# A change to a kernel

A Trainium2 kernel in Tile for eight cores. Each change is traced through the code before it is run; then its result is given, and at the end why.

## The inputs

From the reference program:

~~~python
D_MODEL = 1024
BATCH = 1
SEQ = 256
DEPTH = 2
D_RNN = D_MODEL
RG_HEADS = 4
RG_BLOCK = D_RNN // RG_HEADS
RG_CONV_WIDTH = 4
RG_C = 8.0
D_CONV = D_MODEL
CONV_KERNEL = 31
D_FF = D_MODEL * 7 // 2
N_EXPERTS = 8
TOP_K = 2
D_FF_EXPERT = D_MODEL * 7 // 2
RMS_EPS = 1e-6
LN_EPS = 1e-5
kernel_name = "hybrid_rglru_conformer_moe_trunk"
_drawn_inputs = setup_float32
def setup_float32(seed: int = 0) -> dict:
    key = jax.random.key(0)
    ks = jax.random.split(key, 32)
    f32 = jnp.float32
    n_even = (DEPTH + 1) // 2
    n_odd = DEPTH // 2
    def nrm(k, shape, fan_in):
        return jax.random.normal(k, shape, f32) * (fan_in ** -0.5)
    def small(k, shape, scale=0.02):
        return jax.random.normal(k, shape, f32) * scale
    u = jax.random.uniform(ks[11], (n_even, D_RNN), f32, minval=0.9, maxval=0.999)
    rec_lambda = jnp.log(u) - jnp.log1p(-u)
    return {
        "x": jax.random.normal(ks[0], (BATCH, SEQ, D_MODEL), f32),
        "norm_mix": 1.0 + small(ks[1], (DEPTH, D_MODEL)),
        "norm_ffn": 1.0 + small(ks[2], (DEPTH, D_MODEL)),
        "norm_out": 1.0 + small(ks[3], (D_MODEL,)),
        "rec_w_in": nrm(ks[4], (n_even, D_MODEL, 2 * D_RNN), D_MODEL),
        "rec_conv_w": nrm(ks[5], (n_even, RG_CONV_WIDTH, D_RNN), RG_CONV_WIDTH),
        "rec_conv_b": small(ks[6], (n_even, D_RNN)),
        "rec_gate_a_w": nrm(ks[7], (n_even, RG_HEADS, RG_BLOCK, RG_BLOCK), RG_BLOCK),
        "rec_gate_a_b": small(ks[8], (n_even, RG_HEADS, RG_BLOCK)),
        "rec_gate_x_w": nrm(ks[9], (n_even, RG_HEADS, RG_BLOCK, RG_BLOCK), RG_BLOCK),
        "rec_gate_x_b": small(ks[10], (n_even, RG_HEADS, RG_BLOCK)),
        "rec_lambda": rec_lambda,
        "rec_w_out": nrm(ks[12], (n_even, D_RNN, D_MODEL), D_RNN),
        "ffn_w_gate_up": nrm(ks[13], (n_even, D_MODEL, 2 * D_FF), D_MODEL),
        "ffn_w_down": nrm(ks[14], (n_even, D_FF, D_MODEL), D_FF),
        "cnv_w_pw1": nrm(ks[15], (n_odd, D_MODEL, 2 * D_CONV), D_MODEL),
        "cnv_b_pw1": small(ks[16], (n_odd, 2 * D_CONV)),
        "cnv_dw_w": nrm(ks[17], (n_odd, CONV_KERNEL, D_CONV), CONV_KERNEL),
        "cnv_dw_b": small(ks[18], (n_odd, D_CONV)),
        "cnv_ln_g": 1.0 + small(ks[19], (n_odd, D_CONV)),
        "cnv_ln_b": small(ks[20], (n_odd, D_CONV)),
        "cnv_w_pw2": nrm(ks[21], (n_odd, D_CONV, D_MODEL), D_CONV),
        "cnv_b_pw2": small(ks[22], (n_odd, D_MODEL)),
        "moe_router": nrm(ks[23], (n_odd, D_MODEL, N_EXPERTS), D_MODEL),
        "moe_w_gate_up": nrm(ks[24], (n_odd, N_EXPERTS, D_MODEL, 2 * D_FF_EXPERT), D_MODEL),
        "moe_w_down": nrm(ks[25], (n_odd, N_EXPERTS, D_FF_EXPERT, D_MODEL), D_FF_EXPERT),
    }
def setup_float32(seed=0):
    import zlib
    import numpy as np
    out = dict(_drawn_inputs(seed))
    spreads = {}
    factors = {'norm_out': 27.07,
     'rec_gate_a_b': 8.0,
     'rec_gate_x_b': 8.0,
     'cnv_ln_b': 2.967,
     'cnv_b_pw1': 3.46,
     'cnv_dw_b': 2.718,
     'cnv_ln_g': 2.818}
    for name, (base, spread) in spreads.items():
        noise = np.random.default_rng([zlib.crc32(name.encode()), seed]).standard_normal(out[name].shape)
        drawn = base * np.exp(spread * noise) if base else spread * noise
        out[name] = __import__('jax').numpy.asarray(drawn.astype(out[name].dtype))
    for name, factor in factors.items():
        out[name] = (out[name] * factor).astype(out[name].dtype)
    return out
def setup_inputs():
    return {k: jnp.asarray(v).astype(jnp.bfloat16) for k, v in setup_float32(0).items()}
~~~

## The kernel

This version passes the check below. Parts that the changes do not touch are left out, as marked.

~~~python
import concourse.bass as bass
import concourse.tile as tile
from concourse import mybir, masks
BF = mybir.dt.bfloat16
FH = mybir.dt.float16
F32 = mybir.dt.float32
U32 = mybir.dt.uint32
I32 = mybir.dt.int32
A = mybir.AluOpType
ACT = mybir.ActivationFunctionType
ET = mybir.EngineType
PSUM = bass.MemoryType.PSUM
EIGHT = ("core_a", "core_b", "hbm")
HEAD = ("core_a", "core_b")
GROUPS = [list(range(8))]
P = 128
T = 256
CAP = 128
CAPS = (64, 72, 80, 88, 96, 104, 112, 120, 128)
FE = 3584
RMS_EPS = 1e-6
LN_EPS = 1e-5
def input_shard_spec():
    return {
        "rec_gate_a_w": (None, HEAD, None, "hbm"),
# ... lines 26 to 37 left out
    }
def kernel(tc, ins, outs):
    with tc.manual_schedule(engines={ET.PE, ET.DVE, ET.Activation, ET.Pool, ET.SP}):
        body(tc, ins, outs)
def body(tc, ins, outs):
    nc = tc.nc
    out = outs[0]
    V, G, S, PE, SP = nc.vector, nc.gpsimd, nc.scalar, nc.tensor, nc.sync
    def exchange(dst, src, repeat=None, rearrange=None):
        with tc.collective(replica_groups=GROUPS, shared_outs=[dst], sems=1) as cc:
            (recv,) = cc.sems
            inc = cc.remote_dma_broadcast_einops(dst, src, remote_sem=recv, repeat=repeat, rearrange=rearrange)
            cc.wait_inc(recv, inc, acquire=[dst])
    def exchange_stats(dst, src, sdst, ssrc):
        with tc.collective(replica_groups=GROUPS, shared_outs=[dst, sdst], sems=2) as cc:
            r0, r1 = cc.sems
            i0 = cc.remote_dma_broadcast_einops(dst, src, remote_sem=r0, repeat="R p f -> S p R f")
            i1 = cc.remote_dma_broadcast_einops(sdst, ssrc(), remote_sem=r1, repeat="R p f -> S p R f")
            cc.wait_inc(r0, i0, acquire=[dst])
            cc.wait_inc(r1, i1, acquire=[sdst])
    def load(out, in_, after=None):
        d = SP.dma_start(out=out, in_=in_)
        if after is not None:
            tc.add_manual_dep(d.ins, after.ins.name, mybir.DependencyInfo(mybir.DependencyClass.Sync, mybir.DependencyReason.DATA), reason="pace")
        return d
    with (
        tc.tile_pool(name="persist", bufs=1) as pool,
        tc.tile_pool(name="work", bufs=1) as work,
        tc.tile_pool(name="region", bufs=1) as region,
        tc.tile_pool(name="psum", bufs=1, space=PSUM) as psum,
    ):
        def ps(tag, dt=F32, n=512):
            return psum.tile([P, n], dt, name="ps_" + tag, tag=tag)
        def at(offset, shape, dt, name):
            return region.tile(shape, dt, name=name, tag=name, offset=offset)
        def slot(tag, shape, dt, name):
            return work.tile(shape, dt, name=name, tag=tag)
        xs = slot("slot0", [P, 2, 1024], BF, "xs")
        for k in range(2):
            load(xs[:, k, :], ins["x"][0, k * P:(k + 1) * P, :])
# ... lines 78 to 81 left out
        S.dma_start(out=rown[:], in_=ins["norm_mix"].rearrange("l (k p) -> (l k) p", p=P))
        ident = work.tile([P, P], BF, name="ident")
# ... lines 84 to 111 left out
        rt = work.tile([P, 8], BF, name="rt")
# ... lines 113 to 123 left out
        def load_bulk(n, after=None):
            for _ in range(n):
                kind, b, h, q = bulk.pop(0)
                if kind == "g":
                    if gu[b] is None:
                        gu[b] = pool.tile([P, 8, 2, 512], BF, name="gu%d" % b) if b < 6 else at(0, [P, 8, 2, 512], BF, "gu6")
                    load(gu[b][:, 2 * q:2 * q + 2, h, :], gsrc[:, 2 * q:2 * q + 2, h, b * 512:b * 512 + 512], after)
                else:
                    if wd[b] is None:
                        wd[b] = at((24576, 32768, 40960, 49152, 57344, 65536, 16384)[b], [P, 4, 1024], BF, "wd%d" % b)
                    load(wd[b][:, q, :], dsrc[:, 4 * b + q, :], after)
                after = None
        load_bulk(2)
        onesb = work.tile([P, P], BF, name="onesb")
        V.memset(onesb[:], 1.0)
        onesf = work.tile([P, P], F32, name="onesf")
        V.memset(onesf[:], 1.0)
        pw = ps("f")
        for _ in range(11):
            PE.matmul(pw[:, 0:P], lhsT=onesb[:], rhs=onesb[:], start=True, stop=True)
        mhalf = work.tile([P, 2], F32, name="mhalf")
        V.memset(mhalf[:], -0.5)
        identh = work.tile([P, P], FH, name="identh")
        V.tensor_copy(identh[:], ident[:])
        identf = work.tile([P, P], F32, name="identf")
        V.tensor_copy(identf[:], ident[:])
        ident4 = at(24064, [P, P], BF, "ident4")
        V.tensor_scalar(ident4[:], ident[:], 4.0, None, A.mult)
        upper = work.tile([P, P], BF, name="upper")
        G.affine_select(out=upper[:], in_=onesb[:], pattern=[[1, P]], compare_op=A.is_gt, fill=0.0, base=0, channel_multiplier=-1)
        iota = work.tile([P, CAP], FH, name="iota")
        G.iota(iota[:], [[1, CAP]], base=0, channel_multiplier=0, allow_small_or_imprecise_dtypes=True)
        G.dma_start(out=rowb[2:33, :], in_=ins["cnv_dw_w"][0])
# ... lines 157 to 159 left out
        limits = work.tile([1, len(CAPS)], F32, name="limits")
        for i, c in enumerate(CAPS):
            V.memset(limits[:, i:i + 1], float(c))
        invh = work.tile([P, P], FH, name="invh")
        V.memset(invh[:], 1.0 / 1024)
        invb = work.tile([P, P], BF, name="invb")
        V.memset(invb[:], 1.0 / 1024)
        fill = work.tile([P, T], BF, name="fill")
        V.memset(fill[:], 0.5)
        def warm(n, src=None, tag="f"):
            pw = ps(tag)
            src = fill[:] if src is None else src
            for _ in range(n):
                PE.matmul(pw[:, 0:T], lhsT=onesb[:] if src.dtype == BF else identh[:], rhs=src, start=True, stop=True)
        def rstd(dst, src, n, eps):
            V.tensor_scalar(dst, src, 1.0 / n, eps, A.mult, A.add)
            np_, w = dst.shape
            G.tensor_tensor(dst, dst, mhalf[:np_, :w], A.pow)
        def spread_diag(r2):
            dd = slot("dd", [P, 2, P], F32, "dd")
            for t in range(2):
                V.tensor_scalar(dd[:, t, :], identf[:], r2[:, t:t + 1], None, A.mult)
            return dd
        def spread(r2, name, o=None, dd=None):
            if dd is None:
                dd = spread_diag(r2)
            pb = ps("m")
            for t in range(2):
                PE.matmul(pb[:, t * P:t * P + P], lhsT=onesf[:], rhs=dd[:, t, :], start=True, stop=True)
            if o is None:
                return pb
            rb = at(o, [P, T], F32, "rb" + name)
            S.copy(rb[:], pb[:, 0:T])
            return (pb, rb) if name == "b" else rb
        veca = work.tile([P, 29], F32, name="veca")
        pv = ps("y0", BF, 1024)
        ss = work.tile([P, 2], F32, name="ss")
        rs = work.tile([P, 2], F32, name="rs")
        col = work.tile([P, 12], F32, name="col")
        junk = slot("slot4", [P, 2, 1024], BF, "junk")
        for t in range(2):
            S.activation(junk[:, t, :], xs[:, t, :], ACT.Square, accum_out=ss[:, t:t + 1])
        xT = slot("slot3", [P, 8, T], FH, "xT")
        pxs = [ps("g", BF, 1024), ps("u", BF, 1024)]
        for t in range(2):
            for k in range(8):
                PE.transpose(pxs[k // 4][:, (k % 4) * T + t * P:(k % 4) * T + t * P + P], xs[:, t, k * P:k * P + P], ident[:])
            if t == 0:
                PE.transpose(pv[:, 0:16], rown[:], ident[:16, :16])
                V.tensor_copy(veca[:, 13:29], pv[:, 0:16])
                for _ in range(4):
                    PE.matmul(pw[:, 0:P], lhsT=onesb[:], rhs=onesb[:], start=True, stop=True)
        pv1 = ps("y1", BF, 1024)
        def gain(k):
            src = pxs[k // 4][:, (k % 4) * T:(k % 4) * T + T]
            if k >= 4:
                S.activation(xT[:, k, :], src, ACT.Copy, scale=veca[:, 13 + k:14 + k])
            else:
                V.tensor_scalar(xT[:, k, :], src, veca[:, 13 + k:14 + k], None, A.mult)
        for k in range(8):
            gain(k)
            if k == 1:
                rstd(rs[:], ss[:], 1024, RMS_EPS)
        px0, px1, py = ps("g2"), ps("u2"), ps("f")
        for k in (0, 4, 1, 5, 2, 6, 3, 7):
            if k == 1:
                PE.transpose(pv1[:, 0:13], rowa[:], ident[:13, :13])
            PE.matmul(px0[:, 0:T], lhsT=wx[:, k, 0:P], rhs=xT[:, k, :], start=(k == 0), stop=(k == 7))
            PE.matmul(px1[:, 0:T], lhsT=wx[:, k, P:T], rhs=xT[:, k, :], start=(k == 0), stop=(k == 7))
        V.tensor_copy(veca[:, 0:13], pv1[:, 0:13])
        V.scalar_tensor_tensor(col[:, 0:1], veca[:, 12:13], -1.0, veca[:, 12:13], A.mult, A.min)
        dgr = at(38912, [P, 8, P], BF, "dgr")
# ... lines 232 to 290 left out
        V.tensor_tensor(yh[:], hs[:], ge2[:], A.mult)
        S.activation(col[:, 7:8], col[:, 0:1], ACT.Silu)
        yg = slot("slot2", [P, 8, T], FH, "yg")
        exchange(yg[:], yh[:], repeat="R p f -> S p R f")
        vecb = work.tile([P, 68], F32, name="vecb")
        pv2 = ps("m", BF, 1024)
# ... lines 297 to 299 left out
        hg = work.tile([P, 1], F32, name="hg")
        V.tensor_scalar(hg[:], vecb[:, 1:2], 0.5, None, A.mult)
        dgc = at(49152, [P, 31, P], BF, "dgc")
        def taps(a, b):
            for j in range(a, b):
                m = V.tensor_scalar(dgc[:, j, :], ident[:], vecb[:, 2 + j:3 + j], 0.5, A.mult, A.mult)
            return m
        m_p1 = taps(0, 3)
        taps(3, 11)
        wh = work.tile([P, 8], F32, name="wh")
# ... lines 310 to 312 left out
        for t in range(2):
            PE.matmul(ph[:, t * P:t * P + P], lhsT=xo[:, t, :], rhs=ident4[:], start=(t == 0), stop=False)
        for k in range(8):
            m = PE.matmul(ph[:, 0:T], lhsT=wout[:, k, :], rhs=yg[:, k, :], start=False, stop=(k == 7))
            if k == 0:
                m_e1 = m
        h1b = at(65536 + 6720, [P, T], FH, "h1b")
        S.activation(h1b[:], ph[:, 0:T], ACT.Copy, scale=0.25)
        h1g = slot("slot0", [P, 8, T], FH, "h1g")
        sg1 = work.tile([P, 8, 2], F32, name="sg1")
        sg2 = work.tile([P, 8, 2], F32, name="sg2")
        pace = []
        def token_squares(src, name):
            def make():
                sq = at(66560 if name == "1" else 67584, [P, T], BF, "sq" + name)
                S.activation(sq[:], src, ACT.Square)
                pst = ps("y0")
                for t in range(2):
                    PE.matmul(pst[:, t:t + 1], lhsT=sq[:, t * P:t * P + P], rhs=onesb[:, 0:1], start=True, stop=True)
                st = work.tile([P, 2], F32, name="st" + name)
                pace.append(V.tensor_copy(st[:], pst[:, 0:2]))
                return st[:]
            return make
        exchange_stats(h1g[:], h1b[:], sg1[:], token_squares(h1b[:], "1"))
        pw1 = at(57344, [P, 2, 8, P], BF, "pw1")
        psrc = ins["cnv_w_pw1"][0].rearrange("(k p) n -> p k n", p=P)
        fdn = at(40960, [P, 4, 1024], BF, "fdn")
# ... lines 340 to 344 left out
        def token_rstd(sg, name):
            r2 = work.tile([P, 2], F32, name="r2" + name)
            V.tensor_reduce(r2[:], sg[:].rearrange("p r t -> p t r"), mybir.AxisListType.X, A.add)
            rstd(r2[:], r2[:], 1024, RMS_EPS)
            return r2
        hn = slot("slot3", [P, 8, T], FH, "hn")
        for k in range(8):
            V.tensor_scalar(hn[:, k, :], h1g[:, k, :], vecb[:, 34 + k:35 + k], None, A.mult)
        r1 = token_rstd(sg1, "a")
        load(fdn[:, 2, :], fdsrc[:, 2, :], after=pace[0])
        load(fdn[0:64, 3, :], ins["ffn_w_down"][0, 384:448, :])
        load(pw1[:, 1], psrc[:, :, bass.ds(pid * P + 1024, P)])
        load(pw1[:, 0], psrc[:, :, bass.ds(pid * P, P)])
        pw2 = at(0, [P, 8, P], BF, "pw2")
        load(pw2[:], ins["cnv_w_pw2"][0].rearrange("(k p) n -> p k n", p=P)[:, :, bass.ds(pid * P, P)])
        g4 = at(22528, [4, T], BF, "g4")
        load(g4[:], ins["norm_out"].rearrange("(j f) -> j f", j=4))
        load_bulk(10)
        pf = [ps("g"), ps("g2"), ps("u"), ps("u2")]
        for i in range(4):
            for k in range(8):
                if i < 3:
                    for h in range(2):
                        PE.matmul(pf[i][:, h * T:h * T + T], lhsT=fgu[:, k, h, i * P:i * P + P], rhs=hn[:, k, :],
                                  start=(k == 0 and h == 0), stop=(k == 7 and h == 1))
                else:
                    for h in range(2):
                        PE.matmul(pf[3][64 * h:64 * h + 64, 0:T], lhsT=fgu[:, k, h, 384:448], rhs=hn[:, k, :], start=(k == 0), stop=(k == 7))
            if i == 0:
                rb1 = spread(r1, "a", 65536)
        taps(19, 23)
        blk = work.tile([P, P], F32, name="blk")
        b32 = work.tile([P, 32], F32, name="b32")
        V.tensor_reduce(b32[:], identf[:].rearrange("p (i c) -> p c i", i=4), mybir.AxisListType.X, A.add)
        V.tensor_scalar(blk[:].rearrange("p (j c) -> p j c", j=4), b32[:].unsqueeze(1).to_broadcast([P, 4, 32]), 1.0 / 1024, None, A.mult)
        fold = work.tile([P, 48], FH, name="fold")
        V.memset(fold[:], 0.0)
        comb = work.tile([P, 136], FH, name="comb")
        V.memset(comb[:], 0.0)
        with nc.allow_low_precision("exact: zeros and ones"):
            V.tensor_reduce(fold[:, 16:32], identf[:].rearrange("p (r c) -> p c r", r=8), mybir.AxisListType.X, A.add)
        V.tensor_copy(comb[:, 0:128].rearrange("p (t e) -> p t e", e=8)[:, :, 7], fold[:, 16:32])
        actf = at(61440, [P, 4, T], FH, "actf")
        gs = slot("slot5", [P, 4, T], F32, "gs")
        us = slot("slot2", [P, 4, T], F32, "us")
        for i in range(4):
            m = P if i < 3 else 64
            V.tensor_tensor(gs[0:m, i, :], pf[i][0:m, 0:T], rb1[0:m, :], A.mult)
            S.activation(gs[0:m, i, :], gs[0:m, i, :], ACT.Silu)
            usl = pf[i][:, T:2 * T] if i < 3 else pf[3][64:P, 0:T]
            V.tensor_tensor(us[0:m, i, :], usl, rb1[P - m:P, :], A.mult)
            V.tensor_tensor(actf[0:m, i, :], us[0:m, i, :], gs[0:m, i, :], A.mult)
        part = slot("slot4", [P, 8, T], FH, "part")
        pd = [ps("y0"), ps("y1"), ps("g"), ps("g2"), ps("u")]
        fdv = fdn[:].rearrange("p i (m q) -> p i q m", q=8)
        def fdown(q, i):
            m = P if i < 3 else 64
            bk = q // 2 if q < 7 else 4
            w = 2 if bk < 3 else 1
            PE.matmul(pd[bk][:, (q % w) * T:(q % w) * T + T], lhsT=fdv[0:m, i, q], rhs=actf[0:m, i, :],
                      start=(i == 0 and q % w == 0), stop=(i == 3 and q % w == w - 1))
# ... lines 406 to 416 left out
        for bk in range(3):
            o = part[:, 2 * bk:2 * bk + 2, :].rearrange("p a b -> p (a b)")
            if bk == 1:
                V.tensor_copy(o, pd[bk][:])
            else:
                S.copy(o, pd[bk][:])
        V.tensor_copy(part[:, 6, :], pd[3][:, 0:T])
        m_p3 = S.copy(part[:, 7, :], pd[4][:, 0:T])
        prt = slot("slot1", [P, 8, T], FH, "prt")
        with tc.collective(replica_groups=GROUPS, shared_outs=[prt[:]], sems=4) as cc:
            incs = [sum(cc.remote_dma_broadcast_einops(prt[:, q, :], part[:, q, :], remote_sem=cc.sems[i], rearrange="R (S t) f -> S (R t) f")
                        for q in (2 * i, 2 * i + 1)) for i in range(4)]
            for i in range(4):
                cc.wait_inc(cc.sems[i], incs[i], acquire=[prt[:, 2 * i:2 * i + 2, :]])
        s4 = at(70208, [4, 4, 32], BF, "s4")
        V.tensor_copy(s4[:], ident[0:4, 0:4].unsqueeze(2).to_broadcast([4, 4, 32]))
        pgg = ps("y0")
        PE.matmul(pgg[:, 0:T], lhsT=s4[:].rearrange("p a b -> p (a b)"), rhs=g4[:], start=True, stop=True)
        gfo = work.tile([P, T], BF, name="gfo")
        S.copy(gfo[:], pgg[:, 0:T])
        ph2 = ps("m")
        PE.matmul(ph2[:, 0:T], lhsT=identh[:], rhs=h1b[:], start=True, stop=False)
        for q in range(8):
            if q == 6:
                warm(5, part[:, 7, :])
            PE.matmul(ph2[:, 0:T], lhsT=comb[:, 7 - q:135 - q], rhs=prt[:, q, :], start=False, stop=(q == 7))
        h2b = at(65536 + 7232, [P, T], FH, "h2b")
        V.tensor_copy(h2b[:], ph2[:, 0:T])
        h2g = slot("slot2", [P, 8, T], FH, "h2g")
        exchange_stats(h2g[:], h2b[:], sg2[:], token_squares(ph2[:, 0:T], "2"))
        load_bulk(1, after=m_p3)
        warm(13, h2b[:])
        hn2 = slot("slot3", [P, 8, T], FH, "hn2")
        for k in range(8):
            if k == 1:
                r2 = token_rstd(sg2, "b")
            if k in (2, 4, 6):
                S.activation(hn2[:, k, :], h2g[:, k, :], ACT.Copy, scale=veca[:, 21 + k:22 + k])
            else:
                V.tensor_scalar(hn2[:, k, :], h2g[:, k, :], veca[:, 21 + k:22 + k], None, A.mult)
        dd2 = spread_diag(r2)
        load_bulk(12, after=pace[1])
        pvg, pvv = ps("g"), ps("u")
        for k in range(8):
            PE.matmul(pvg[:, 0:T], lhsT=pw1[:, 1, k, :], rhs=hn2[:, k, :], start=(k == 0), stop=(k == 7))
        def pvv_part(ks):
            for k in ks:
                PE.matmul(pvv[:, 0:T], lhsT=pw1[:, 0, k, :], rhs=hn2[:, k, :], start=(k == 0), stop=(k == 7))
        pvs = at(65536, [P, T], F32, "pvs")
        S.copy(pvs[:], pvg[:, 0:T])
        pvv_part(range(0, 3))
        pb2, rb2 = spread(r2, "b", 66560 + 2048, dd2)
        pvv_part(range(3, 8))
        warm(8)
        tg = at(66560, [P, T], F32, "tg")
        V.tensor_tensor(tg[:], pvs[:], pb2[:, 0:T], A.mult)
        S.activation(tg[:], tg[:], ACT.Tanh, scale=0.5, bias=hg[:])
        tv = slot("slot1", [P, T], F32, "tv")
        V.tensor_tensor(tv[:], pvv[:, 0:T], rb2[:], A.mult)
        V.tensor_scalar(tv[:], tv[:], vecb[:, 0:1], None, A.add)
        up = at(65536 + 4096, [P, 30 + T], FH, "up")
        V.memset(up[:, 0:30], 0.0)
        V.scalar_tensor_tensor(up[:, 30:], tg[:], 1.0, tv[:], A.add, A.mult)
        pcv = ps("y0")
        for j in range(23):
            PE.matmul(pcv[:, 0:T], lhsT=dgc[:, j, :], rhs=up[:, j:j + T], start=(j == 0), stop=False)
        cacc = [at(65536 + 2048 * (1 - i), [P, T], FH, "cacc%d" % i) for i in range(2)]
        for i in range(8):
            tap, acc = up[:, 23 + i:23 + i + T], cacc[i % 2][:]
            if i < 2:
                V.tensor_scalar(acc, tap, wh[:, i:i + 1], None, A.mult)
            else:
                V.scalar_tensor_tensor(acc, tap, wh[:, i:i + 1], acc, A.mult, A.add)
        for i in range(2):
            PE.matmul(pcv[:, 0:T], lhsT=identh[:], rhs=cacc[i][:], start=False, stop=(i == 1))
        uc = at(65024, [P, T], FH, "uc")
        m_uc = S.activation(uc[:], pcv[:, 0:T], ACT.Identity, bias=vecb[:, 33:34])
        ut = work.tile([P, 8, 32], FH, name="ut")
        exchange(ut[:], uc[:].rearrange("p (s t) -> p s t", s=8), rearrange="R p S f -> S p R f")
        load_bulk(5, after=m_uc)
        rtg = work.tile([P, 8], FH, name="rtg")
        V.tensor_scalar(rtg[:], rt[:], vecb[:, 67:68], None, A.mult)
        pidf = work.tile([P, 1], F32, name="pidf")
        V.tensor_copy(pidf[:], iota[:, bass.ds(pid, 1)])
        S.activation(col[:, 8:9], col[:, 11:12], ACT.Sqrt)
        warm(7, uc[:])
        pl, pq = ps("g"), ps("u")
# ... lines 504 to 508 left out
        S.activation(usq[:], un[:], ACT.Square)
        ug = slot("slot1", [P, 8, 32], F32, "ug")
        V.tensor_tensor(ug[:], un[:], vecb[:, 50:58].unsqueeze(2).to_broadcast([P, 8, 32]), A.mult)
        warm(8)
# ... lines 513 to 515 left out
        vr = work.tile([P, 2, 32], F32, name="vr")
        V.tensor_scalar(vr[:, 0, :], pq[:, 0:32], 1.0, LN_EPS, A.mult, A.add)
        S.activation(vr[:, 0, :], vr[:, 0, :], ACT.Sqrt)
        S.activation(col[:, 9:10], col[:, 0:1], ACT.Silu)
        V.reciprocal(vr[:, 1, :], vr[:, 0, :])
        V.tensor_tensor(ug[:], ug[:], vr[:, 1, :].unsqueeze(1).to_broadcast([P, 8, 32]), A.mult)
        V.tensor_tensor(ug[:], ug[:], vecb[:, 58:66].unsqueeze(2).to_broadcast([P, 8, 32]), A.add)
        sl = work.tile([P, 8, 32], FH, name="sl")
        m_sl = S.activation(sl[:], ug[:], ACT.Silu)
        slg = slot("slot5", [P, 8, T], FH, "slg")
        slf = sl[:].rearrange("p k t -> p (k t)")
        exchange(slg[:], slf, repeat="R p f -> S p R f")
        load_bulk(3, after=m_sl)
        ph3 = [ps("g2"), ps("u2")]
        hx = h2b[:].rearrange("p (s x t) -> p x s t", s=8, x=2)
        for x in range(2):
            PE.matmul(ph3[x][:, 0:P], lhsT=identh[:], rhs=hx[:, x], start=True, stop=False)
        warm(14, slf)
        slx = slg[:].rearrange("p r (k t) -> p r k t", k=8)
        h3c = work.tile([P, 2, P], FH, name="h3c")
        h3s = work.tile([P, 2, P], BF, name="h3s")
        for x in range(2):
            for k in range(8):
                PE.matmul(ph3[x][:, 0:P], lhsT=pw2[:, k, :], rhs=slx[:, :, k, 16 * x:16 * x + 16], start=False, stop=(k == 7))
        bias = vecb[:, 66:67]
        V.tensor_scalar(h3c[:, 0, :], ph3[0][:, 0:P], bias, None, A.add)
        S.activation(h3s[:, 0, :], h3c[:, 0, :], ACT.Square)
        V.tensor_scalar(h3c[:, 1, :], ph3[1][:, 0:P], bias, None, A.add)
        V.tensor_tensor(h3s[:, 1, :], h3c[:, 1, :], h3c[:, 1, :], A.mult)
        plg, ptr = ps("g"), ps("u", FH, 1024)
# ... lines 546 to 549 left out
        st9 = work.tile([P, 2, 9], F32, name="st9")
        V.tensor_copy(st9[:], plg[:, 0:32].rearrange("p (x c) -> p x c", x=2)[:, :, 0:9])
        h3r = work.tile([P, T], FH, name="h3r")
        m_p7 = S.copy(h3r[:], ptr[:, 0:T])
        ha = slot("slot0", [P, 8, 2, P], FH, "ha")
        haf = ha[:].rearrange("p r x c -> p r (x c)")
        sg9 = work.tile([P, 8, 18], F32, name="sg9")
        with tc.collective(replica_groups=GROUPS, shared_outs=[haf, sg9[:]], sems=2) as cc:
            rg, rh = cc.sems
            ginc = cc.remote_dma_broadcast_einops(sg9[:], st9[:].rearrange("p x c -> p (x c)"), remote_sem=rg, repeat="R p f -> S p R f")
            inc = cc.remote_dma_broadcast_einops(haf, h3r[:], remote_sem=rh, repeat="R p f -> S p R f")
            cc.wait_inc(rg, ginc, acquire=[sg9[:]])
            cc.wait_inc(rh, inc, acquire=[haf])
        load_bulk(len(bulk), after=m_p7)
        ownm = work.tile([P, 1], F32, name="ownm")
        V.tensor_reduce(ownm[:], identf[:, bass.ds(pid * 16, 16)], mybir.AxisListType.X, A.add)
        osel = work.tile([P, 2, 32], FH, name="osel")
        for x in range(2):
            V.tensor_scalar(osel[:, x, :], fold[:, 16 - 16 * x:48 - 16 * x], ownm[:], None, A.mult)
        warm(18, h3r[:])
        lg = work.tile([P, 2, 9], F32, name="lg")
        V.tensor_reduce(lg[:].rearrange("p x c -> p (x c)"), sg9[:].rearrange("p r c -> p c r"), mybir.AxisListType.X, A.add)
        r3 = work.tile([P, 2], F32, name="r3")
        rstd(r3[:], lg[:, :, 8], 1024, RMS_EPS)
        m8 = work.tile([P, 2, 8], F32, name="m8")
        i8 = work.tile([P, 2, 8], U32, name="i8")
# ... lines 576 to 579 left out
        eq = work.tile([P, 2, 2], F32, name="eq")
        V.tensor_copy(eq[:], i8[:, :, 0:2])
        V.tensor_scalar(eq[:], eq[:], pidf[:], None, A.is_equal)
        mk = work.tile([P, 2], BF, name="mk")
        V.tensor_tensor(mk[:], eq[:, :, 0], eq[:, :, 1], A.add)
        mr = work.tile([P, 2], F32, name="mr")
        V.tensor_tensor(mr[:], mk[:], r3[:], A.mult)
        df = work.tile([P, 2], F32, name="df")
        V.tensor_tensor(df[:], m8[:, :, 0], m8[:, :, 1], A.subtract)
        V.tensor_tensor(df[:], df[:], r3[:], A.mult)
        S.activation(df[:], df[:], ACT.Tanh, scale=0.5)
        pp = ps("m")
        PE.matmul(pp[:, 0:2], lhsT=upper[:], rhs=mk[:], start=True, stop=False)
        PE.matmul(pp[:, 1:2], lhsT=onesb[:], rhs=mk[:, 0:1], start=False, stop=False)
        for x in range(2):
            PE.matmul(pp[:, 2:3], lhsT=onesb[:], rhs=mk[:, x:x + 1], start=False, stop=(x == 1))
        warm(6)
        pos = work.tile([P, 3], F32, name="pos")
        V.tensor_copy(pos[:], pp[:, 0:3])
        hT = slot("slot3", [P, 8, CAP], FH, "hT")
        sel = work.tile([P, 2, CAP], FH, name="sel")
        selg = work.tile([P, 2, CAP], FH, name="selg")
        def select(dst, scale):
            for x in range(2):
                V.tensor_scalar(dst[:, x, :], iota[:], pos[:, x:x + 1], scale[:, x:x + 1], A.is_equal, A.mult)
        def gather():
            for h in range(2):
                for i in range(2):
                    c = 4 * h + 2 * i
                    pgt = ps((("g", "u"), ("f", "m"))[i][h])
                    for kk in range(2):
                        for x in range(2):
                            PE.matmul(pgt[:, kk * CAP:kk * CAP + CAP], lhsT=ha[:, c + kk, x, :], rhs=sel[:, x, :], start=(x == 0), stop=(x == 1))
                    if c:
                        V.tensor_tensor(hT[:, c:c + 2, :], pgt[:, 0:2 * CAP].rearrange("p (a b) -> p a b", a=2),
                                        vecb[:, 42 + c:44 + c].unsqueeze(2).to_broadcast([P, 2, CAP]), A.mult)
                    else:
                        for kk in range(2):
                            S.activation(hT[:, kk, :], pgt[:, kk * CAP:kk * CAP + CAP], ACT.Copy, scale=vecb[:, 42 + kk:43 + kk])
        select(sel, mr)
        over = work.tile([1, len(CAPS)], F32, name="over")
        V.tensor_scalar(over[:], limits[:], pos[0:1, 2:3], None, A.is_lt)
        arm = work.tile([1, 1], I32, name="arm")
        with nc.allow_low_precision("small integer"):
            V.tensor_reduce(arm[:], over[:], mybir.AxisListType.X, A.add)
        gather()
        gm = work.tile([P, 2], F32, name="gm")
        gd = work.tile([P, 2], F32, name="gd")
        V.tensor_tensor(gd[:], eq[:, :, 0], eq[:, :, 1], A.subtract)
        V.tensor_tensor(gd[:], gd[:], df[:], A.mult)
        V.tensor_tensor(gd[:], gd[:], mk[:], A.add)
        V.tensor_scalar(gm[:], gd[:], 0.5, None, A.mult)
        select(selg, gm)
        sgT = work.tile([P, 2, 2, P], FH, name="sgT")
        sgs = slot("slot5", [P, 2, 512], F32, "sgs")
        ye = slot("slot2", [P, 2, 1024], FH, "ye")
        yo = slot("slot4", [P, 2, 1024], FH, "yo")
        am = [work.tile([P, 512], FH, name="am%d" % i) for i in range(2)]
        def act(b, n, o):
            pgb = ps("g2" if b % 2 == 0 else "g")
            pub = ps("u2" if b % 2 == 0 else "u")
            for h, dst in ((0, pgb), (1, pub)):
                for i in range(4):
                    for k in range(8):
                        PE.matmul(dst[:, i * n:i * n + n], lhsT=gu[b][:, k, h, i * P:i * P + P], rhs=hT[:, k, 0:n], start=(k == 0), stop=(k == 7))
            yield
            S.activation(sgs[:, b % 2, 0:4 * n], pgb[:, 0:4 * n], ACT.Silu)
            V.tensor_tensor(am[b % 2][:, 0:4 * n], sgs[:, b % 2, 0:4 * n], pub[:, 0:4 * n], A.mult)
            yield
        def down(yp, b, n, order):
            for i, h in order:
                PE.matmul(yp[h][:], lhsT=am[b % 2][:, i * n:i * n + CAP], rhs=wd[b][:, i, h * 512:h * 512 + 512],
                          start=(b == 0 and i == 0), stop=(b == 6 and i == 3))
        def down_t(yt, b, n):
            for i in range(4):
                for c in range(8):
                    PE.matmul(yt[c // 4][:, (c % 4) * CAP:(c % 4) * CAP + n], lhsT=wd[b][:, i, c * P:c * P + P],
                              rhs=am[b % 2][:, i * (CAP if b == 1 else n):i * (CAP if b == 1 else n) + n],
                              start=(b == 1 and i == 0 and c % 4 == 0), stop=(b == 5 and i == 3 and c % 4 == 3))
        both = [(i, h) for i in range(4) for h in range(2)]
        def head(yp, o):
            V.memset(yo[:, 0, :], 0.0)
            a = act(0, CAP, o)
            next(a)
            psg = ps("f", FH, 1024)
            for x in range(2):
                PE.transpose(psg[:, x * P:x * P + P], selg[:, x, :], identh[:])
            next(a)
            a = act(1, CAP, o)
            next(a)
            down(yp, 0, CAP, both)
            V.tensor_copy(sgT[:, o, :, :], psg[:, 0:2 * P].rearrange("p (a b) -> p a b", a=2))
            next(a)
        def rest(yp, n, last, o):
            yt = [ps("f"), ps("m")]
            yts = yo[:, 0, :].rearrange("p (c n) -> p c n", c=8)
            for b in range(2, 7):
                a = act(b, n, o)
                next(a)
                if b == 6:
                    next(a)
                down_t(yt, b - 1, n)
                if b < 6:
                    next(a)
            for h, e in ((0, S.copy), (1, V.tensor_copy)):
                e(yts[:, 4 * h:4 * h + 4, 0:n], yt[h][:].rearrange("p (c n) -> p c n", c=4)[:, :, 0:n])
            def turn(h):
                for c in range(4):
                    PE.matmul(yp[h][:, c * P:c * P + P], lhsT=yts[:, 4 * h + c, :], rhs=identh[:], start=False, stop=False)
            down(yp, 6, n, [(0, 0), (1, 0), (2, 0), (0, 1), (1, 1)])
            turn(0)
            down(yp, 6, n, [(3, 0), (2, 1)])
            turn(1)
            down(yp, 6, n, [(3, 1)])
            S.copy(ye[0:n, o, 0:512], yp[0][0:n, :])
            V.tensor_copy(ye[0:n, o, 512:1024], yp[1][0:n, :])
            if last:
                scatter(n, o, 0)
                for x in range(2):
                    for j in range(4):
                        PE.matmul(yp[0][32 * j:32 * j + 32, 0:T], lhsT=osel[:, x, :], rhs=ha[:, 2 * j:2 * j + 2, x, :], start=(x == 0), stop=False)
                scatter(n, o, 1)
        def scatter(n, o, h):
            for x in range(2):
                po = ps(("g", "g2", "u", "u2")[2 * x + h])
                for i in range(o + 1):
                    m = P if i < o else n
                    PE.matmul(po[:], lhsT=sgT[0:m, i, x, :], rhs=ye[0:m, i, h * 512:h * 512 + 512], start=(i == 0), stop=(i == o))
                if x:
                    V.tensor_copy(yo[:, x, h * 512:h * 512 + 512], po[:])
                else:
                    S.copy(yo[:, x, h * 512:h * 512 + 512], po[:])
        dispatch = {e: nc.values_load(arm[0:1, 0:1], engines=[e], min_val=0, max_val=len(CAPS)) for e in (ET.PE, ET.DVE, ET.Activation)}
        hint = tc.switch_hint(dispatch, len(CAPS) + 1, "expert")
        yp = [ps("y0"), ps("y1")]
        head(yp, 0)
        for case in tc.Switch(dispatch, len(CAPS) + 1, hint):
            if case < len(CAPS):
                rest(yp, CAPS[case], True, 0)
            else:
                rest(yp, CAP, False, 0)
                V.tensor_scalar(pos[:], pos[:], -float(CAP), None, A.add)
                select(sel, mr)
                gather()
                select(selg, gm)
                head(yp, 1)
                rest(yp, CAP, True, 1)
        yr = slot("slot1", [P, 2, 1024], FH, "yr")
        with tc.collective(replica_groups=GROUPS, shared_outs=[yr[:]], sems=1) as cc:
            (recv,) = cc.sems
            inc = sum(cc.remote_dma_broadcast_einops(yr[:, x, 512 * h:512 * h + 512], yo[:, x, 512 * h:512 * h + 512], remote_sem=recv,
                                                     rearrange="R (S t) f -> S (R t) f") for h in range(2) for x in range(2))
            cc.wait_inc(recv, inc, acquire=[yr[:]])
        pf3 = yp[0]
        for x in range(2):
            for j in range(4):
                PE.matmul(pf3[32 * j:32 * j + 32, 0:T], lhsT=fold[:, 16 - 16 * x:48 - 16 * x], rhs=yr[:, x, j * T:j * T + T], start=False, stop=(x == 1))
        s3 = work.tile([P, 1], F32, name="s3")
        jk = slot("dd", [P, T], F32, "jk")
        S.activation(jk[:], pf3[:, 0:T], ACT.Square, accum_out=s3[:])
        pr = ps("m")
        PE.matmul(pr[:, 0:1], lhsT=blk[:], rhs=s3[:], start=True, stop=True)
        r4 = work.tile([P, 1], F32, name="r4")
        rstd(r4[:], pr[:, 0:1], 1.0, RMS_EPS)
        of = work.tile([P, T], BF, name="of")
        V.scalar_tensor_tensor(of[:], pf3[:, 0:T], r4[:], gfo[:], A.mult, A.mult)
        oa = slot("slot2", [P, 8, T], BF, "oa")
        with tc.collective(replica_groups=GROUPS, shared_outs=[oa[:]], sems=2) as cc:
            incs = [cc.remote_dma_broadcast_einops(oa[64 * i:64 * i + 64], of[64 * i:64 * i + 64, :], remote_sem=cc.sems[i], repeat="R p f -> S p R f")
                    for i in range(2)]
            for i in range(2):
                cc.wait_inc(cc.sems[i], incs[i], acquire=[oa[64 * i:64 * i + 64]])
        for j in range(4):
            (nc.sync, nc.scalar)[j % 2].dma_start(
                out=out[0].rearrange("(r t) n -> t r n", r=8)[:, :, j * T:j * T + T], in_=oa[32 * j:32 * j + 32, :, :])
~~~

## The check

Each version is built for the chip and then run in the instruction-level simulator with its race detector on. The run must end, and the outputs must be finite and agree with the reference within bounds. A version can fail by a data race, a semaphore race, a deadlock, NaN or inf, wrong values, a read of memory that it has not written, or a refusal by the build. The simulator fills memory that was never written with NaN and refuses most reads of bytes that still belong to an earlier tile. Tile gives a tile its slot at its first write; tiles of one tag take their slots in the order in which the code first writes them, while other ready work may be reordered; a deadlock over slots is found when the kernel is built. The race detector takes semaphore waits and drains, with what follows from them, as order. Queue order serves between TensorE's matmuls and transposes, except in the row-tile case below; on another engine it does not order a compute instruction's write after an earlier compute instruction's read, whatever the distance. It also counts as data races, when nothing orders them, two engines on one PSUM bank and 32-partition quadrant, reads included; two matmuls from different row tiles of one tiling mode into one bank and quadrant; and two Pool instructions in which different Q7 cores both read or both write the same 16 partitions, the cores being counted from each operand's start partition. A wait on an engine's compute instruction covers its earlier compute instructions. Most reads of SBUF or PSUM bytes last written under another tensor's name are refused, padding included.

## Change 1, to the kernel above

~~~diff
--- before.py
+++ after.py
@@ -141,6 +141,8 @@
         pw = ps("f")
         for _ in range(11):
             PE.matmul(pw[:, 0:P], lhsT=onesb[:], rhs=onesb[:], start=True, stop=True)
+        epsc = work.tile([P, 1], F32, name="epsc")
+        V.memset(epsc[:], RMS_EPS)
         mhalf = work.tile([P, 2], F32, name="mhalf")
         V.memset(mhalf[:], -0.5)
         identh = work.tile([P, P], FH, name="identh")
@@ -373,6 +375,9 @@
             if i == 0:
                 rb1 = spread(r1, "a", 65536)
         taps(19, 23)
+        pw1g = at(32768, [P, 2, 8, P], FH, "pw1g")
+        for k in range(8):
+            V.tensor_scalar(pw1g[:, :, k, :], pw1[:, :, k, :], veca[:, 21 + k:22 + k], None, A.mult)
         blk = work.tile([P, P], F32, name="blk")
         b32 = work.tile([P, 32], F32, name="b32")
         V.tensor_reduce(b32[:], identf[:].rearrange("p (i c) -> p c i", i=4), mybir.AxisListType.X, A.add)
@@ -446,27 +451,20 @@
         exchange_stats(h2g[:], h2b[:], sg2[:], token_squares(ph2[:, 0:T], "2"))
         load_bulk(1, after=m_p3)
         warm(13, h2b[:])
-        hn2 = slot("slot3", [P, 8, T], FH, "hn2")
-        for k in range(8):
-            if k == 1:
-                r2 = token_rstd(sg2, "b")
-            if k in (2, 4, 6):
-                S.activation(hn2[:, k, :], h2g[:, k, :], ACT.Copy, scale=veca[:, 21 + k:22 + k])
-            else:
-                V.tensor_scalar(hn2[:, k, :], h2g[:, k, :], veca[:, 21 + k:22 + k], None, A.mult)
+        r2 = token_rstd(sg2, "b")
         dd2 = spread_diag(r2)
         load_bulk(12, after=pace[1])
         pvg, pvv = ps("g"), ps("u")
         for k in range(8):
-            PE.matmul(pvg[:, 0:T], lhsT=pw1[:, 1, k, :], rhs=hn2[:, k, :], start=(k == 0), stop=(k == 7))
+            PE.matmul(pvg[:, 0:T], lhsT=pw1g[:, 1, k, :], rhs=h2g[:, k, :], start=(k == 0), stop=(k == 7))
         def pvv_part(ks):
             for k in ks:
-                PE.matmul(pvv[:, 0:T], lhsT=pw1[:, 0, k, :], rhs=hn2[:, k, :], start=(k == 0), stop=(k == 7))
+                PE.matmul(pvv[:, 0:T], lhsT=pw1g[:, 0, k, :], rhs=h2g[:, k, :], start=(k == 0), stop=(k == 7))
         pvs = at(65536, [P, T], F32, "pvs")
         S.copy(pvs[:], pvg[:, 0:T])
-        pvv_part(range(0, 3))
+        pvv_part(range(0, 5))
         pb2, rb2 = spread(r2, "b", 66560 + 2048, dd2)
-        pvv_part(range(3, 8))
+        pvv_part(range(5, 8))
         warm(8)
         tg = at(66560, [P, T], F32, "tg")
         V.tensor_tensor(tg[:], pvs[:], pb2[:, 0:T], A.mult)
@@ -602,11 +600,11 @@
         def select(dst, scale):
             for x in range(2):
                 V.tensor_scalar(dst[:, x, :], iota[:], pos[:, x:x + 1], scale[:, x:x + 1], A.is_equal, A.mult)
-        def gather():
+        def gather(banks):
             for h in range(2):
                 for i in range(2):
                     c = 4 * h + 2 * i
-                    pgt = ps((("g", "u"), ("f", "m"))[i][h])
+                    pgt = ps(banks[i][h])
                     for kk in range(2):
                         for x in range(2):
                             PE.matmul(pgt[:, kk * CAP:kk * CAP + CAP], lhsT=ha[:, c + kk, x, :], rhs=sel[:, x, :], start=(x == 0), stop=(x == 1))
@@ -622,7 +620,7 @@
         arm = work.tile([1, 1], I32, name="arm")
         with nc.allow_low_precision("small integer"):
             V.tensor_reduce(arm[:], over[:], mybir.AxisListType.X, A.add)
-        gather()
+        gather((("g", "u"), ("f", "m")))
         gm = work.tile([P, 2], F32, name="gm")
         gd = work.tile([P, 2], F32, name="gd")
         V.tensor_tensor(gd[:], eq[:, :, 0], eq[:, :, 1], A.subtract)
@@ -661,17 +659,16 @@
             V.memset(yo[:, 0, :], 0.0)
             a = act(0, CAP, o)
             next(a)
-            psg = ps("f", FH, 1024)
+            psg = ps("f" if o == 0 else "g", FH, 1024)
             for x in range(2):
                 PE.transpose(psg[:, x * P:x * P + P], selg[:, x, :], identh[:])
             next(a)
+            V.tensor_copy(sgT[:, o, :, :], psg[:, 0:2 * P].rearrange("p (a b) -> p a b", a=2))
             a = act(1, CAP, o)
             next(a)
             down(yp, 0, CAP, both)
-            V.tensor_copy(sgT[:, o, :, :], psg[:, 0:2 * P].rearrange("p (a b) -> p a b", a=2))
             next(a)
         def rest(yp, n, last, o):
-            yt = [ps("f"), ps("m")]
             yts = yo[:, 0, :].rearrange("p (c n) -> p c n", c=8)
             for b in range(2, 7):
                 a = act(b, n, o)
@@ -686,19 +683,19 @@
             def turn(h):
                 for c in range(4):
                     PE.matmul(yp[h][:, c * P:c * P + P], lhsT=yts[:, 4 * h + c, :], rhs=identh[:], start=False, stop=False)
-            down(yp, 6, n, [(0, 0), (1, 0), (2, 0), (0, 1), (1, 1)])
+            down(yp, 6, n, [(0, 0), (0, 1), (1, 0), (1, 1)])
             turn(0)
-            down(yp, 6, n, [(3, 0), (2, 1)])
             turn(1)
-            down(yp, 6, n, [(3, 1)])
+            down(yp, 6, n, [(2, 0), (3, 0), (2, 1), (3, 1)])
             S.copy(ye[0:n, o, 0:512], yp[0][0:n, :])
             V.tensor_copy(ye[0:n, o, 512:1024], yp[1][0:n, :])
             if last:
-                scatter(n, o, 0)
                 for x in range(2):
                     for j in range(4):
-                        PE.matmul(yp[0][32 * j:32 * j + 32, 0:T], lhsT=osel[:, x, :], rhs=ha[:, 2 * j:2 * j + 2, x, :], start=(x == 0), stop=False)
+                        PE.matmul(yt[0][32 * j:32 * j + 32, 0:T], lhsT=osel[:, x, :], rhs=ha[:, 2 * j:2 * j + 2, x, :], start=(x == 0), stop=False)
+                scatter(n, o, 0)
                 scatter(n, o, 1)
+                S.activation(col[:, 8:9], col[:, 11:12], ACT.Sqrt)
         def scatter(n, o, h):
             for x in range(2):
                 po = ps(("g", "g2", "u", "u2")[2 * x + h])
@@ -713,6 +710,7 @@
         hint = tc.switch_hint(dispatch, len(CAPS) + 1, "expert")
         yp = [ps("y0"), ps("y1")]
         head(yp, 0)
+        yt = [ps("f"), ps("m")]
         for case in tc.Switch(dispatch, len(CAPS) + 1, hint):
             if case < len(CAPS):
                 rest(yp, CAPS[case], True, 0)
@@ -720,7 +718,7 @@
                 rest(yp, CAP, False, 0)
                 V.tensor_scalar(pos[:], pos[:], -float(CAP), None, A.add)
                 select(sel, mr)
-                gather()
+                gather((("g", "u"), ("g2", "u2")))
                 select(selg, gm)
                 head(yp, 1)
                 rest(yp, CAP, True, 1)
@@ -730,25 +728,26 @@
             inc = sum(cc.remote_dma_broadcast_einops(yr[:, x, 512 * h:512 * h + 512], yo[:, x, 512 * h:512 * h + 512], remote_sem=recv,
                                                      rearrange="R (S t) f -> S (R t) f") for h in range(2) for x in range(2))
             cc.wait_inc(recv, inc, acquire=[yr[:]])
-        pf3 = yp[0]
+        pf3 = yt[0]
         for x in range(2):
             for j in range(4):
                 PE.matmul(pf3[32 * j:32 * j + 32, 0:T], lhsT=fold[:, 16 - 16 * x:48 - 16 * x], rhs=yr[:, x, j * T:j * T + T], start=False, stop=(x == 1))
         s3 = work.tile([P, 1], F32, name="s3")
         jk = slot("dd", [P, T], F32, "jk")
         S.activation(jk[:], pf3[:, 0:T], ACT.Square, accum_out=s3[:])
-        pr = ps("m")
+        pr = ps("y1")
         PE.matmul(pr[:, 0:1], lhsT=blk[:], rhs=s3[:], start=True, stop=True)
         r4 = work.tile([P, 1], F32, name="r4")
-        rstd(r4[:], pr[:, 0:1], 1.0, RMS_EPS)
+        S.activation(s3[:], pr[:, 0:1], ACT.Sqrt, bias=epsc[:])
+        V.reciprocal(r4[:], s3[:])
         of = work.tile([P, T], BF, name="of")
         V.scalar_tensor_tensor(of[:], pf3[:, 0:T], r4[:], gfo[:], A.mult, A.mult)
         oa = slot("slot2", [P, 8, T], BF, "oa")
-        with tc.collective(replica_groups=GROUPS, shared_outs=[oa[:]], sems=2) as cc:
-            incs = [cc.remote_dma_broadcast_einops(oa[64 * i:64 * i + 64], of[64 * i:64 * i + 64, :], remote_sem=cc.sems[i], repeat="R p f -> S p R f")
-                    for i in range(2)]
-            for i in range(2):
-                cc.wait_inc(cc.sems[i], incs[i], acquire=[oa[64 * i:64 * i + 64]])
+        with tc.collective(replica_groups=GROUPS, shared_outs=[oa[:]], sems=4) as cc:
+            incs = [cc.remote_dma_broadcast_einops(oa[32 * i:32 * i + 32], of[32 * i:32 * i + 32, :], remote_sem=cc.sems[i], repeat="R p f -> S p R f")
+                    for i in range(4)]
+            for i in range(4):
+                cc.wait_inc(cc.sems[i], incs[i], acquire=[oa[32 * i:32 * i + 32]])
         for j in range(4):
             (nc.sync, nc.scalar)[j % 2].dma_start(
                 out=out[0].rearrange("(r t) n -> t r n", r=8)[:, :, j * T:j * T + T], in_=oa[32 * j:32 * j + 32, :, :])
~~~

### Trace

1. The diff, hunk by hunk.
 - Adds `epsc`, [P,1] F32 in `work`.
 - Adds `pw1g`, FH, region bytes 32768 to 36864 (2*8*128*2 = 4096). Eight DVE multiplies write it from `pw1` and `veca`.
 - Removes `hn2` (slot3). The pw1 matmuls take `pw1g` and `h2g`; the `pvv_part` split moves from 3 to 5.
 - `gather(banks)` takes its PSUM tags as an argument.
 - `head`: `psg` is tag "f" or "g", and the `sgT` copy moves up.
 - `rest`: `yt` moves out to before the Switch; `down` of block 6 and `turn` are reordered; the residual goes to `yt[0]`; a Sqrt is added.
 - Overflow gather uses g, u, g2, u2.
 - Tail: `pf3 = yt[0]`, `pr` on "y1", Sqrt plus reciprocal, and the last exchange in four parts with sems=4.

2. `epsc` is filled by `V.memset(epsc[:], RMS_EPS)` long before its only read, as `bias=epsc[:]`. An ACTIVATE takes a per-partition bias pointer, as the Trainium skill's ScalarE page states. The growth is 4 data bytes per partition.

3. Does `pw1g` read initialised bytes? `pw1` halves 1 and 0 are loaded just before `load(pw2[:]...)`, and both come before the multiplies in the code. For k=0 the scalar is `veca[:, 21:22]`, for k=4 column 25, for k=7 column 28. `V.tensor_copy(veca[:, 13:29], pv[:, 0:16])` filled all of them. Input and output are [P,2,128] with BF to FH conversion and an fp32 pointer scalar, all in SBUF.

4. Can the DVE stall for ever there? The multiplies need the `pw1` loads on SP. Ahead of those sit `load(fdn[:, 2, :], ..., after=pace[0])` and the next `fdn` load. `pace[0]` is a DVE copy issued long before. No printed load up to `pw1` waits on anything after the multiplies, so the wait is finite.

5. Whose bytes does `pw1g` take? The allocation of `fgu` is left out. Its shape, 8*2*448 BF, is 14336 bytes, which may well cover 32768. The last printed `fgu` read is in the i=3 trip of the `pf` loop, before `pw1g` in code order, so a release would come first. Among printed tiles, `dgr` starts at 38912, `fdn` at 40960, `dgc` at 49152, `pw1` at 57344, and none touches it.
 - The only printed overlap is `wd[1]` at 32768 to 40960. If it were first written before `pw1g`, the kernel would hang, because `wd[1]` lives to the experts.
 - The order in `bulk` is left out. The printed calls before `pw1g` pop 2 + 10 = 12 entries, while the full list is 7*8 + 7*4 = 84. With g blocks first, `wd[1]` falls in the final `load_bulk(len(bulk)...)`; with g and d interleaved by block, at entries 21 to 24, within `load_bulk(12, after=pace[1])`.
 - In those orders the load waits for the `pvv` matmuls, which do not need it. The unseen order leaves a small doubt only.

6. Is the algebra the same? The old product was sum over k of pw1 times (h2g times gain), the gain being indexed by the contraction partition p and k. `pw1g[p, h, k, :]` is scaled by the same `veca[p, 21+k]`. FH by FH operands match. Gains are near 1, so fp16 has range and at least bf16's precision. `pvv_part(0,5)` then `(5,8)` covers k 0 to 7 once, with start at 0 and stop at 7; the spread between them writes bank "m", not "u".

7. Slots after `hn2` goes: slot3 runs xT, hn, hT. `h2g` in slot2 is now read by matmuls up to pvv k=7; among printed tiles `ye` follows it there, much later. `r2` is made by `token_rstd(sg2, "b")` before `spread_diag(r2)`.

8. The PSUM tags around `yt`. In `head(yp, 0)` `psg` holds "f". Its reader is the moved `V.tensor_copy(sgT...)`. `yt[0]` is first written in `rest` at b=2, `down_t(yt, 1, n)`.
 - What if the slot wait is placed in case 0 only and another case runs? That matmul reads `am[1]`, written by a DVE multiply issued after the `sgT` copy. A wait on a DVE instruction covers earlier ones, so the `psg` read is ordered in every case.
 - For `yt[1]` on "m", the earlier user is the initial `gather`; its DVE reads feed `hT`, needed by `act(0)`. Also ordered.

9. Does anything else claim "f" or "m" while `yt` is live? In the overflow case the gather takes g, g2 for h=0 and u, u2 for h=1; `head(yp, 1)` puts `psg` on "g". There `act(0)` uses g2 and u2, `psg` is copied, and only then does `act(1)` write "g": its copy is issued before `ps("g")` is rewritten. No `warm` call follows the Switch start. So no cycle over slots.

10. A tile first written inside cases and used after the Switch is the new pattern. `ye` is already created outside, first written inside the cases and shared by all of them, but not read later. `yo` is partly written inside and read later, but gets its slot before. Every case ends in a `rest` with `last` True, so every case writes `yt`. The builder's handling of the combination is not printed; nothing printed refuses it.

11. Block 6 order: (0,0),(0,1),(1,0),(1,1), turn 0, turn 1, (2,0),(3,0),(2,1),(3,1). Each pair occurs once; each bank's last matmul has i=3 and so stop. `turn` reads `yts`, written by the S and V copies before it; columns n to 127 are zero from `V.memset(yo[:, 0, :], 0.0)`. `scatter` later overwrites `yo[:, 0, :]` only after `ye`, hence after turn.

12. Residual in `yt[0]`: first trip x=0, j=0 writes partitions 0 to 31, columns 0 to 255, start True. j=3 writes 96 to 127, and x=1 adds. The Trainium skill's PSUM page says start clears the bank in the written quadrants only, so the four j groups do not disturb each other. The old contents were read by `S.copy` into `yts`, and the PE waited on that through `turn(0)`. Scatter uses g, g2, u, u2, so bank "f" is untouched until `pf3[...]` adds with start=False and stops at x=1. All these matmuls have K=128, so no row tiles differ in that bank.

13. Overflow, second `rest`: `down_t` restarts at b=1, i=0 for c%4==0, clearing the bits over all partitions; the first pass does not write the residual because `last` is False. Hence one residual only.

14. The added `S.activation(col[:, 8:9], col[:, 11:12], ACT.Sqrt)` repeats an existing instruction on the same columns, so its input is initialised. It writes nothing that is read for the result.

15. Tail. `pr` on "y1" follows `yp[1]`, whose last read is the copy into `ye`. `s3` is overwritten by Sqrt only after reading `pr`, which follows the matmul that read `s3`. `r4` is 1/sqrt(mean + eps), the same as pow -0.5. The DVE read of `pf3` follows `r4`, which follows both ACT reads, so ACT and DVE do not meet in bank "f". Sqrt error, measured at 58 ULP, is far below bf16 output rounding.

16. Last exchange: slices 32i for i=0 to 3 cover 128 partitions, with one semaphore each and its own acquire. The output DMA j reads `oa[32 * j:32 * j + 32]`, exactly the slice acquired by wait j. sems=4 already occurs for `prt`.

17. Weighing: no certain fault was met. The riskiest new access is `yt[0]`, written in cases and continued after the Switch; it is closed by the `am[1]` dependency and by `gather((("g", "u"), ("g2", "u2")))`, which keeps its bank free. Second is `pw1g` over unseen region tenants, where a misjudged order would hang. The forecast is a pass.

Verdict before the run: it passes the check (chance of passing: 77 in 100).

### Result

The version passed the check.

## Why change 1 passed

A near version deadlocked:

~~~text
concourse.bass_interp.DeadlockException: Deadlock detected!
Tile ps_f_6773 (needed by I-6774, InstMatmult from kernel.py::610) is waiting for a slot of tag 'f' of pool 'psum' (bufs=1); all of that tag's slots are held by ps_f_1371.
If the tiles on a line above must be live at the same time, raise bufs= for their tag or give some of them another tag.
Core 0, ins I-6775, InstMatmult from kernel.py::610 deadlocked waiting for instruction I-6774, InstMatmult from kernel.py::610 to start in instruction I-6775
Core 0, ins I-6776, InstMatmult from kernel.py::610 deadlocked waiting for instruction I-6775, InstMatmult from kernel.py::610 to start in instruction I-6776
[cut]
~~~

From that version to this one:

~~~diff
--- before.py
+++ after.py
@@ -601,9 +601,9 @@
             for x in range(2):
                 V.tensor_scalar(dst[:, x, :], iota[:], pos[:, x:x + 1], scale[:, x:x + 1], A.is_equal, A.mult)
-        def gather():
+        def gather(banks):
             for h in range(2):
                 for i in range(2):
                     c = 4 * h + 2 * i
-                    pgt = ps((("g", "u"), ("f", "m"))[i][h])
+                    pgt = ps(banks[i][h])
                     for kk in range(2):
                         for x in range(2):
@@ -621,5 +621,5 @@
         with nc.allow_low_precision("small integer"):
             V.tensor_reduce(arm[:], over[:], mybir.AxisListType.X, A.add)
-        gather()
+        gather((("g", "u"), ("f", "m")))
         gm = work.tile([P, 2], F32, name="gm")
         gd = work.tile([P, 2], F32, name="gd")
@@ -660,12 +660,12 @@
             a = act(0, CAP, o)
             next(a)
-            psg = ps("f", FH, 1024)
+            psg = ps("f" if o == 0 else "g", FH, 1024)
             for x in range(2):
                 PE.transpose(psg[:, x * P:x * P + P], selg[:, x, :], identh[:])
             next(a)
+            V.tensor_copy(sgT[:, o, :, :], psg[:, 0:2 * P].rearrange("p (a b) -> p a b", a=2))
             a = act(1, CAP, o)
             next(a)
             down(yp, 0, CAP, both)
-            V.tensor_copy(sgT[:, o, :, :], psg[:, 0:2 * P].rearrange("p (a b) -> p a b", a=2))
             next(a)
         def rest(yp, n, last, o):
@@ -719,5 +719,5 @@
                 V.tensor_scalar(pos[:], pos[:], -float(CAP), None, A.add)
                 select(sel, mr)
-                gather()
+                gather((("g", "u"), ("g2", "u2")))
                 select(selg, gm)
                 head(yp, 1)
~~~

The place most likely to break is PSUM tag "f" with one slot (`bufs=1`). The change makes `yt[0]` the accumulator that outlives the Switch: `rest` writes it, the residual matmuls restart it (`start=(x == 0)`), and `pf3 = yt[0]` continues it after the join. From its first write until the tail's Square and final product have read it, no other tile of tag "f" can get the slot.

The overflow arm would ask for that slot between its two `rest` calls. In the near version `gather()` always took `(("g", "u"), ("f", "m"))`, so the arm's gather needed a new "f" tile while `yt[0]`, still to be written and read later in program order, held the slot. The message fits: `ps_f_6773`, needed by an InstMatmult, waits while `ps_f_1371` holds tag 'f'. The first hunk begins at line 601, so `kernel.py::610` is the `pgt` matmul in `gather`. The first call of `gather` asks for the same tags in the version that passed, so the waiter is the arm's call; of the printed "f" tiles before it, only `yt[0]` is used again later, so it is the holder.

`gather((("g", "u"), ("g2", "u2")))` removes that request, and `psg = ps("f" if o == 0 else "g", FH, 1024)` removes the next one, in `head(yp, 1)`. Putting "g" there requires `psg` to be read before `act(1, CAP, o)` writes its own "g" tile; the moved `sgT` copy puts that read first in the code, though no run shows that the move was needed. The rule comes from the message: a slot of a full tag is granted only when a holder is released.

On a chip. No chip run of this version is shown, and a pass in the simulator leaves that open.

The trace in hindsight. Step 9 decided it: it walked the overflow arm and found no claim on "f" or "m" while `yt` is live, which is exactly where the near version stopped.

Step 14 is sound, although the writer of `col[:, 11:12]` is in left-out lines: the version before the change passed, and there the same Sqrt already read that column earlier, which the check refuses for unwritten memory.

Step 8's ordering by `am[1]` is sound, but slots were the real hazard and step 9 covers that.

Step 5 rested on the left-out order of `bulk` and allocation of `fgu`, and step 10 on unprinted builder behaviour. The pass settles for the build that `pw1g` finds its space without a slot deadlock and that a tile first written in the arms may be continued after the Switch.

To carry over. When a PSUM tile is made to live across a Switch, list every request for its tag in each arm, helpers called a second time included; with `bufs=1`, a request between its first write and last read deadlocks the build wherever a later use of the tile must follow that request, as the matmuls of the second `rest` follow the arm's gather on TensorE.
